# A change to a kernel

A Trainium2 kernel in raw Bass for eight cores. Each change is traced through the code before it is run; then its result is given, and at the end why.

## The inputs

From the reference program:

~~~python
D_MODEL = 1024
BATCH = 16
SEQ = 2048
DEPTH = 1
D_FF = 2816
N_HEADS = 8
QK_NOPE_DIM = 64
QK_ROPE_DIM = 32
QK_HEAD_DIM = QK_NOPE_DIM + QK_ROPE_DIM
V_HEAD_DIM = 64
Q_LORA_RANK = 384
KV_LORA_RANK = 256
CONV_DIM = 1024
CONV_WIDTH = 3
ROPE_THETA = 10000.0
Q_BLOCK = 128
NORM_EPS = 1e-6
ATTN_OUT_DIM = N_HEADS * V_HEAD_DIM
N_BRANCHES = 2
IN_SIZES = (Q_LORA_RANK, KV_LORA_RANK, QK_ROPE_DIM, CONV_DIM, CONV_DIM, CONV_DIM, D_MODEL, D_MODEL)
IN_DIM = sum(IN_SIZES)
IN_SPLITS = tuple(int(s) for s in np.cumsum(IN_SIZES)[:-1])
kernel_name = "hybrid_mla_shortconv_macaron_block"
def setup_inputs(seed: int = 0) -> dict:
    key = jax.random.key(seed)
    ks = jax.random.split(key, 32)
    def w(k, shape, fan_in):
        return jax.random.normal(k, shape, jnp.float32) * fan_in ** -0.5
    def gain(k, n):
        return 1.0 + 0.02 * jax.random.normal(k, (n,), jnp.float32)
    positions = jnp.broadcast_to(jnp.arange(SEQ, dtype=jnp.int32)[None, :], (BATCH, SEQ))
    return {
        "x": jax.random.normal(ks[0], (BATCH, SEQ, D_MODEL), jnp.float32),
        "positions": positions,
        "ffn1_norm": gain(ks[1], D_MODEL),
        "ffn1_w_gate": w(ks[2], (D_MODEL, D_FF), D_MODEL),
        "ffn1_w_up": w(ks[3], (D_MODEL, D_FF), D_MODEL),
        "ffn1_w_down": w(ks[4], (D_FF, D_MODEL), D_FF),
        "mix_norm": gain(ks[5], D_MODEL),
        "w_in": w(ks[6], (D_MODEL, IN_DIM), D_MODEL),
        "gate_bias": 0.01 * jax.random.normal(ks[7], (N_BRANCHES * D_MODEL,), jnp.float32),
        "q_a_norm": gain(ks[8], Q_LORA_RANK),
        "w_uq": w(ks[9], (Q_LORA_RANK, N_HEADS * QK_HEAD_DIM), Q_LORA_RANK),
        "kv_a_norm": gain(ks[10], KV_LORA_RANK),
        "w_uk": w(ks[11], (KV_LORA_RANK, N_HEADS * QK_NOPE_DIM), KV_LORA_RANK),
        "w_uv": w(ks[12], (KV_LORA_RANK, N_HEADS * V_HEAD_DIM), KV_LORA_RANK),
        "q_head_norm": gain(ks[13], QK_HEAD_DIM),
        "k_head_norm": gain(ks[14], QK_HEAD_DIM),
        "w_proj_attn": w(ks[15], (ATTN_OUT_DIM, D_MODEL), ATTN_OUT_DIM),
        "conv_w": w(ks[16], (CONV_WIDTH, CONV_DIM), CONV_WIDTH),
        "w_proj_conv": w(ks[17], (CONV_DIM, D_MODEL), CONV_DIM),
        "w_out": w(ks[18], (D_MODEL, D_MODEL), D_MODEL),
        "ffn2_norm": gain(ks[19], D_MODEL),
        "ffn2_w_gate": w(ks[20], (D_MODEL, D_FF), D_MODEL),
        "ffn2_w_up": w(ks[21], (D_MODEL, D_FF), D_MODEL),
        "ffn2_w_down": w(ks[22], (D_FF, D_MODEL), D_FF),
    }
~~~

## The kernel

This version passes the check below. Parts that the changes do not touch are left out, as marked.

~~~python
import math
import numpy as np
import concourse.bass as bass
import concourse.mybir as mybir
from concourse.bass_utils import run_bass_kernel_spmd
F32 = mybir.dt.float32
BF16 = mybir.dt.bfloat16
I32 = mybir.dt.int32
AF = mybir.ActivationFunctionType
ALU = mybir.AluOpType
AX = mybir.AxisListType
NCORES = 8
S = 2048
D = 1024
DFF = 2816
NH = 8
# ... lines 17 to 19 left out
TOK = 4096
G = 512
TPG = G // 128
NG = TOK // G
GPS = S // G
NTILE = TOK // 128
NFC = DFF // 128
NPAIR = NFC // 2
UNIT = 1024
NU = TOK // UNIT
UT = UNIT // 128
# ... lines 31 to 94 left out
    for (n, F) in plan:
# ... lines 96 to 127 left out
CONV0 = 4
# ... lines 129 to 131 left out
GBLK = {"P1": (0, 0), "P2": (1, 1), "P6": (5, 2), "P7": (2, 4), "P5": (4, 3), "P4": (3, 6), "P3": (6, 5)}
DORD = ("P1", "P2", "P6", "P5", "P7", "P3", "P4")
DBLK = {"P1": 0, "P2": 1, "P6": 2, "P5": 3, "P7": 4, "P3": 5, "P4": 6}
DBANKS = {"A": (1, 6), "B": (5, 4), "C": (2, 0)}
DCHAIN = {"P1": "A", "P2": "B", "P6": "A", "P5": "C", "P7": "A", "P3": "C", "P4": "A"}
GP = 2 * NU * NPAIR
DP = 2 * NU * 4
# ... lines 139 to 145 stand in the diff
def ring_order(plan):
    off = {"xc": 1024, "gc": 0, "gb": 2048, "ga": 1536, "gt": 2560, "wa": 1024, "wc": 0}
    order, first = [], {}
    for s in plan:
        if s[0] not in DENSE or s[3] != 1 or s[0] == "po" and s[2] % TPG:
# ... lines 151 to 158 left out
def weave(*streams):
    items = []
    for k, st in enumerate(streams):
        total = sum(c for c, _ in st) or 1.0
        at = 0.0
        for n, (c, steps) in enumerate(st):
            items.append((at / total, k, n, steps))
            at += c
    items.sort(key=lambda x: x[:3])
    return [s for it in items for s in it[3]]
# ... lines 169 to 188 left out
def qkv_stream(g):
    t0 = g * TPG
    out = [(0.5, ([("CSL", g)] if g else []) + [("CS", g), ("F", t0)])]
    for tt in range(TPG):
        t = t0 + tt
        if tt + 1 < TPG:
            out.append((1.0, [("F", t + 1)]))
        out.append((1.0, [("MQ", t)]))
        out.append((1.0, [("MK", t)]))
        out.append((1.0, [("B", t)]))
    return out
def dense_tile(kind, g, c):
    return [(0.5, [(kind, g, c, 0)]), (0.5, [(kind, g, c, 1)])]
def conv_stream(g, c0, c1):
    out = []
    for c in range(c0, c1):
        for kind in ("xc", "gc", "gb"):
            out += dense_tile(kind, g, c)
    return out
# ... lines 208 to 220 left out
    return [("HT", g, tt) for tt in range(TPG)]
def load_h(g):
    return [(1.0, [s]) for s in load_steps(g)]
def ffn_unit(fu):
    first, last = fu % NU == 0, fu % NU == NU - 1
# ... lines 226 to 235 stand in the diff
                p.append(("M1", fu - 1, 3, 1))
# ... lines 237 to 283 stand in the diff
    for n in range(UT):
        p.append(("NA", n))
        p.append(("NB", n))
        if n:
            p.append(("NC", n - 1))
# ... lines 289 to 296 stand in the diff
            fill = proj_stream(g - 1) + conv_stream(g, 0, 1) + outp_stream(g - 1) + conv_stream(g, 1, 8)
        else:
            fill = conv_stream(g, CONVP if g else CONV0, 8)
        nxt = qkv_stream(g + 1) + [(2.0, [])] if gi < GPS - 1 else []
        side = []
        if gi and g + 2 < NG:
# ... lines 303 to 312 stand in the diff
            p += weave(proj_stream(g) + conv_stream(g + 1, 0, CONVP) + outp_stream(g), qkv_stream(g + 1) + [(1.0, [])],
                       [(16.0, [])] + load_h(g + 3))
    p += [("HB", NU, k) for k in range(UT)] + [("LD", NU, 0)]
    p += weave(proj_stream(NG - 1) + outp_stream(NG - 1), [(1.0, []), (1.0, [("TS", NU)])])
    for fu in range(NU, 2 * NU):
# ... lines 318 to 320 left out
def PE_COUNT(s):
# ... lines 322 to 325 left out
    return {"G1": 56, "DP": 77, "F": 16, "MQ": 6, "MK": 4, "S": 1, "AV": 1}.get(s[0], 0)
# ... lines 327 to 336 left out
class Queue:
    def __init__(self, e, sem):
        self.e = e
        self.sem = sem
        self.past = {}
    def wait_ge(self, name, val):
        if val > self.past.get(name, 0):
# ... lines 344 to 350 stand in the diff
    nc = bass.Bass("TRN2", target_bir_lowering=False, dynamic_dma_scratch_size=6144)
    woff = {}
    o = 0
    for n, F in weight_plan():
        woff[n] = (o, F)
        o += F
# ... lines 357 to 359 left out
    for n, F in mix_plan():
        moff[n] = (o, F)
        o += F
    MTOT = o
    x_d = nc.dram_tensor("x", [TOK, D], F32, kind="ExternalInput").ap()
    pos_d = nc.dram_tensor("pos", [128, NTILE], I32, kind="ExternalInput").ap()
# ... lines 366 to 369 left out
    out_d = nc.dram_tensor("out", [TOK, D], F32, kind="ExternalOutput").ap()
    x1_d = nc.dram_tensor("x1s", [TOK, D], F32).ap()
    x2_d = nc.dram_tensor("x2s", [TOK, D], F32).ap()
    xh_d = nc.dram_tensor("xhs", [TOK, D], BF16).ap()
    xf_d = nc.dram_tensor("xfs", [TOK, D], BF16).ap()
    cs_d = nc.dram_tensor("css", [128, 2, NTILE * 16], F32).ap()
    wm_d = nc.dram_tensor("wms", [128, MTOT], BF16).ap()
    names = list(SEMS)
    for pre, k in (("xin", UT), ("xr", 4), ("xs", 4), ("xo", 4), ("xq", 4), ("ring", NRING), ("slot", 4), ("wd", 3), ("xm", 2),
                   ("ht", 3), ("tl", 2), ("csr", 2)):
        names += [f"{pre}{i}" for i in range(k)]
    sem = {n: nc.alloc_semaphore(n) for n in names}
# ... lines 382 to 385 left out
    cur = [(nc.sbuf_base + 31) // 32 * 32]
    def mk(name, shape, dt):
        nb = (2 if dt == BF16 else 4) * math.prod(shape)
        t = nc.alloc_sbuf_tensor_at(name, [128] + list(shape), dt, offset=cur[0])
        cur[0] = (cur[0] + nb + 31) // 32 * 32
        assert cur[0] <= HI, (name, cur[0], HI)
        return t
# ... lines 393 to 400 left out
    lms = mk("lms", [2, 8], F32)
    lrl = mk("lrl", [2, 8], F32)
    lr2 = mk("lr2", [2, 8], F32)
# ... lines 404 to 407 left out
    krt = mk("krt", [64], F32)
    kro = mk("kro", [2, 32], F32)
    carry = mk("carry", [8, 2], F32)
    dscr = [mk(f"dscr{i}", [1032], F32) for i in range(2)]
    msq = mk("msq", [2, 8], F32)
    mrr = mk("mrr", [2, 8], F32)
    R0 = cur[0]
    def at(pos):
        cur[0] = R0 + pos
    KB = 1024
    A_HB, A_SLOT, A_ACT, A_WD, A_SROT, A_TMP, A_GM = 0, 28 * KB, 56 * KB, 100 * KB, 177 * KB, 188 * KB, 202 * KB
    assert R0 + 206 * KB <= HI, (R0, HI)
# ... lines 420 to 422 left out
    assert cur[0] == R0 + A_ACT
    act = mk("act", [4, NPAIR, 512], BF16)
    wdT = mk("wdT", [7, NPAIR, 512], BF16)
    assert cur[0] == R0 + A_SROT
    srot = [mk(f"srot{i}", [NPAIR, 128], BF16) for i in range(4)]
    tmp = [[mk(f"tmp{'gu'[x]}{k}", [512], F32) for x in range(2)] for k in range(3)]
    sg = mk("sg", [512], F32)
    assert cur[0] == R0 + A_GM
    growm = mk("growm", [D], F32)
    xr = []
    for i in (2, 3):
        at(A_SLOT + i * 7 * KB)
        xr.append(mk(f"xr{i}", [D], F32)[:])
    xr += [b[:, 0:D] for b in dscr]
    xm_lo = []
    for i in (2, 3):
        at(A_SLOT + i * 7 * KB + 4 * KB)
        xm_lo.append(mk(f"xm{i}", [D], BF16))
    xm_hi = []
    for i in (2, 3):
        at(A_ACT + (i * NPAIR + 9) * KB)
        xm_hi.append(mk(f"xmh{i}", [D], BF16))
    at(A_WD)
    xin0 = [mk(f"xin0_{i}", [D], F32) for i in range(UT)]
    xn0 = [mk(f"xn0_{i}", [D], BF16) for i in range(UT)]
# ... lines 448 to 461 stand in the diff
    CQ = mk("CQ", [TPG, 128], F32)
    glat = mk("glat", [640], F32)
# ... lines 464 to 477 stand in the diff
    at(A_ACT)
    KTg = [None] + [mk(f"KT{i}", [TPG, NH, 128], BF16) for i in range(1, GPS)]
    Vg = [None] + [mk(f"V{i}", [TPG, 4, 192], BF16) for i in range(1, GPS)]
    xo.append(mk("xo1", [G], F32))
    assert cur[0] <= R0 + A_WD
    at(A_WD)
    hT = [None, mk("hT1", [8, G], BF16), None]
    at(A_WD + 11 * KB)
# ... lines 486 to 492 left out
    assert cur[0] <= R0 + A_SROT
    at(A_WD + 8 * KB)
    xo.append(mk("xo2", [G], F32))
    assert cur[0] <= R0 + A_WD + 11 * KB
# ... lines 497 to 499 left out
    assert cur[0] <= R0 + A_TMP
# ... lines 501 to 504 left out
    at(A_TMP + 12 * KB)
    xo.append(mk("xo3", [G], F32))
    assert cur[0] <= R0 + A_GM
# ... lines 508 to 511 left out
        return banks[:, i, :]
    def KTt(st):
        return KTg[st // TPG][:, st % TPG]
    def Vt(st):
        return Vg[st // TPG][:, st % TPG]
# ... lines 517 to 525 stand in the diff
        return n // UT + 1
    def xm_of(j, h):
        return (xm_hi if j == 3 else xm_lo)[h]
    def xr_of(j, h):
        return xr[2 * (j % 2) + h]
# ... lines 531 to 553 left out
    T1 = T1b[:].rearrange("p (h d) -> p h d", h=NH)
    q2 = banks[:, QBANK:QBANK + 2, :].rearrange("p a (h d) -> p (a h) d", d=128)
    def tensor_program(e):
# ... lines 557 to 559 left out
        def dense_bank(kind, g, c, half):
            t = tile_no[kind, g, c]
            if half == 0 or kind == "wa":
                if t < 3:
                    q.wait_ge("ds", 7 * DP // 2)
# ... lines 565 to 568 left out
        for s in plan:
            kind = s[0]
            if kind == "NC":
                n = s[1]
                q.wait_ge("ident", 16)
                q.wait_ge("nxn", n + 1)
# ... lines 575 to 578 left out
            elif kind == "G1":
# ... lines 580 to 593 left out
                for name, x in PORD:
# ... lines 595 to 621 left out
                    wa, hb = GBLK[name]
# ... lines 623 to 625 left out
                    i.then_inc(sem["pp"], 1)
# ... lines 627 to 662 left out
                    i.then_inc(sem["dp"], 1)
# ... lines 664 to 680 left out
                i.then_inc(sem["la"], 1)
                for k in range(8):
                    i = e.matmul(bk(VBANK)[:, 0:320], lhsT=h[:, k, tsl], rhs=wlat[:, k, 384:704], start=k == 0, stop=k == 7)
                i.then_inc(sem["lb"], 1)
# ... lines 685 to 734 left out
            elif kind in DENSE:
# ... lines 736 to 738 left out
                if half == 0 or kind == "wa":
# ... lines 740 to 750 left out
                    elif kind == "po" and c == 0:
                        q.wait_ge("mrg", 8 * (g + 1))
                for k in range(4) if kind == "wa" else range(4 * half, 4 * half + 4):
                    last = k == (3 if kind == "wa" else 7)
# ... lines 755 to 762 left out
                    i = e.matmul(b, lhsT=l_, rhs=r_, start=k == 0, stop=last)
                if half:
                    i.then_inc(sem[kind], 1)
    def scalar_program(e):
        q = Queue(e, sem)
        def scratch(what, g, c):
            k = chunk_no[what, g, c]
            if k < 2:
                q.wait_ge(f"xs{2 + k}", 16 * NG)
                q.wait_ge("mxn", NTILE)
            else:
# ... lines 774 to 777 left out
                else:
                    q.wait_ge("mrg", 8 * pg + pc + 1)
            return dscr[k % 2]
        for s in plan:
            kind = s[0]
            if kind == "NA":
                n = s[1]
# ... lines 785 to 793 stand in the diff
                d = 4 * fu + j
                q.wait_ge("ds", 7 * d + 6 + h)
                q.wait_ge(f"xm{h}", 16 * d)
                e.activation(out=xm_of(j, h)[:], in_=xr_of(j, h), func=AF.Square, scale=1.0 / 32.0,
                             accum_out=msq[:, h, 0:1]).then_inc(sem["msq"], 1)
            elif kind == "RS":
                j = s[1]
                q.wait_ge("rope", 8 * (j + 1) - 1)
                e.activation(out=dscr[0][:, 0:512] if j else dscr[0][:, 512:1024], in_=dscr[1][:, 0:512], func=AF.Sin).then_inc(sem["rope"], 1)
            elif kind == "G1":
                _, fu, c = s
                m = NPAIR * fu + c
                if fu == NU and c == 0:
                    q.wait_ge("at", 4 * NG)
                for x in range(2):
                    q.wait_ge("pp", pp(m, "P1", x))
                    q.wait_ge("mp", 2 * (m - 1) + 1)
                    e.activation(out=tmp[0][x][:], in_=gbank(c, "P1", x), func=AF.Copy).then_inc(sem["cp"], 1)
                q.wait_ge("pp", pp(m, "P6", 0))
                q.wait_ge("md", 2 * m)
                e.activation(out=tmp[1][0][:], in_=gbank(c, "P6", 0), func=AF.Copy).then_inc(sem["cp"], 1)
                q.wait_ge("ad", 6 * m + 1)
                e.activation(out=tmp[0][0][:], in_=tmp[0][0][:], func=AF.Silu).then_inc(sem["si"], 1)
                q.wait_ge("pp", pp(m, "P6", 1))
                e.activation(out=tmp[1][1][:], in_=gbank(c, "P6", 1), func=AF.Copy).then_inc(sem["cp"], 1)
            elif kind == "G2":
                _, fu, c = s
                m = NPAIR * fu + c
                for x in range(2):
                    q.wait_ge("pp", pp(m, "P7", x))
                    q.wait_ge("mp", 2 * m)
                    e.activation(out=tmp[2][x][:], in_=gbank(c, "P7", x), func=AF.Copy).then_inc(sem["cp"], 1)
                q.wait_ge("ad", 6 * m + 3)
                e.activation(out=tmp[2][0][:], in_=tmp[2][0][:], func=AF.Silu).then_inc(sem["si"], 1)
                q.wait_ge("pp", pp(m, "P4", 0))
                if fu == NU and c == 0:
                    q.wait_ge("xq3", 16 * 2 * NG)
                e.activation(out=sg[:], in_=gbank(c, "P4", 0), func=AF.Silu).then_inc(sem["si"], 1)
            elif kind == "G3":
                _, fu, c = s
                m = NPAIR * fu + c
                q.wait_ge("ad", 6 * m + 5)
                e.activation(out=tmp[1][0][:], in_=tmp[1][0][:], func=AF.Silu).then_inc(sem["si"], 1)
            elif kind == "F":
                t = s[1]
                b = t % 2
                q.wait_ge("q5a", t + 1)
                q.wait_ge("lms", t - 1)
                q.wait_ge("lsq", 3 * t)
                e.activation(out=junk[:, 0:384], in_=bk(QBANK)[:, 0:384], func=AF.Square, scale=isq,
                             accum_out=lac[:, b, 0:1]).then_inc(sem["lsq"], 1)
                q.wait_ge("krt", t + 1)
                e.activation(out=junk[:, 384:640], in_=bk(VBANK)[:, 0:256], func=AF.Square, scale=isk,
                             accum_out=lac[:, b, 1:2]).then_inc(sem["lsq"], 1)
                e.activation(out=junk[:, 640:672], in_=bk(VBANK)[:, 256:288], func=AF.Square, scale=ish,
                             accum_out=lac[:, b, 2:3]).then_inc(sem["lsq"], 1)
# ... lines 850 to 854 left out
            elif kind == "MK":
# ... lines 856 to 859 left out
                e.activation(out=SQk, in_=bk(QBANK).rearrange("p (h d) -> p h d", h=NH), func=AF.Square,
                             scale=ish).then_inc(sem["sqk"], 1)
# ... lines 862 to 893 left out
    def vector_program(e):
        q = Queue(e, sem)
        def slot_sums(q, e, fu, c, x):
            r0 = 4 * (2 * (NPAIR * fu + c) + x)
            w = slots[(2 * c + x) % 4]
            q.wait_ge(f"slot{(2 * c + x) % 4}", slot_no(fu, c))
            if c == 1 and fu:
                q.wait_ge(f"xm{x}", 16 * (4 * min(fu, NU) - 1))
            e.tensor_tensor(out=w[:, 4], in0=w[:, 2], in1=w[:, 3], op=ALU.add).then_inc(sem["ss"], 1)
            q.wait_ge("ss", r0 + 1)
            e.tensor_tensor(out=w[:, 5], in0=w[:, 4], in1=w[:, 0], op=ALU.subtract).then_inc(sem["ss"], 1)
            e.tensor_tensor(out=w[:, 2], in0=w[:, 0], in1=w[:, 2], op=ALU.subtract).then_inc(sem["ss"], 1)
            q.wait_ge("ss", r0 + 2)
            e.tensor_tensor(out=w[:, 6], in0=w[:, 1], in1=w[:, 5], op=ALU.subtract).then_inc(sem["ss"], 1)
        def token_sum(q, e, fu, k):
            if fu == 0:
                q.wait_ge("hc", UT)
            else:
                q.wait_ge("hb", 16 * UT * fu)
                q.wait_ge("pp", 14 * NPAIR * fu)
            q.wait_ge("ts", 4 * fu + (0, 1, 0, 2)[k])
            o, a, b = ((12, 16, 0), (8, 20, 12), (16, 20, 16), (24, 4, 8))[k]
            e.tensor_tensor(out=hB[:, o:o + 4], in0=hB[:, a:a + 4], in1=hB[:, b:b + 4], op=ALU.subtract).then_inc(sem["ts"], 1)
        def down_sum(q, e, fu, j, k):
            d = 4 * fu + j
            a = act[:, :, :, j * 128:(j + 1) * 128]
            s1, s2, s4 = (srot[(3 * j + n) % 4][:] for n in range(3))
            if k == 0:
                e.tensor_tensor(out=s1, in0=a[:, 2], in1=a[:, 3], op=ALU.add).then_inc(sem["dsm"], 1)
            elif k == 1:
                q.wait_ge("dsm", 4 * d + 1)
                if j:
                    q.wait_ge("dp", 7 * (d - 1) + 4)
                e.tensor_tensor(out=s2, in0=s1, in1=a[:, 0], op=ALU.subtract).then_inc(sem["dsm"], 1)
            elif k == 2:
                q.wait_ge("dsm", 4 * d + 1)
                e.tensor_tensor(out=a[:, 2], in0=a[:, 0], in1=a[:, 2], op=ALU.subtract).then_inc(sem["dsm"], 1)
            else:
                q.wait_ge("dsm", 4 * d + 2)
                if j:
                    q.wait_ge("dp", 7 * (d - 1) + 3)
                e.tensor_tensor(out=s4, in0=a[:, 1], in1=s2, op=ALU.subtract).then_inc(sem["dsm"], 1)
        def mix_norm(q, e, fu, j, h):
# ... lines 937 to 939 left out
            e.scalar_tensor_tensor(out=xm_of(j, h)[:], in0=xr_of(j, h), scalar=mrr[:, h, 0:1], in1=growm[:],
                                   op0=ALU.mult, op1=ALU.mult).then_inc(sem["mxn"], 1)
        for s in plan:
            kind = s[0]
            if kind == "NB":
                n = s[1]
# ... lines 946 to 951 stand in the diff
                n = s[1]
                q.wait_ge("ptr", n + 1)
                tv = bk(n).bitcast(BF16).rearrange("p (a b) -> p a b", a=8)
                p0 = 16 * (n // 4)
                e.tensor_copy(out=hB[:, p0:p0 + 8, (n % 4) * 128:(n % 4 + 1) * 128], in_=tv).then_inc(sem["hc"], 1)
            elif kind == "TS":
                for k in range(4):
                    token_sum(q, e, s[1], k)
                for x in range(2):
                    slot_sums(q, e, s[1], 0, x)
            elif kind == "M2":
                _, fu, j, h = s
                mix_norm(q, e, fu, j, h)
            elif kind == "WT":
                _, fu, k = s
                k0 = 4 * (NPAIR * (fu // NU) + k)
                q.wait_ge(f"wd{k % 3}", wd_no(fu, k))
                w = wdT[:, :, k, :]
                e.tensor_tensor(out=w[:, 3], in0=w[:, 4], in1=w[:, 0], op=ALU.subtract).then_inc(sem["wt"], 1)
                q.wait_ge("wt", k0 + 1)
                e.tensor_tensor(out=w[:, 2], in0=w[:, 5], in1=w[:, 3], op=ALU.subtract).then_inc(sem["wt"], 1)
                e.tensor_tensor(out=w[:, 4], in0=w[:, 5], in1=w[:, 4], op=ALU.subtract).then_inc(sem["wt"], 1)
                q.wait_ge("wt", k0 + 2)
                e.tensor_tensor(out=w[:, 6], in0=w[:, 1], in1=w[:, 2], op=ALU.subtract).then_inc(sem["wt"], 1)
            elif kind == "G1":
                _, fu, c = s
                m = NPAIR * fu + c
                for x in range(2):
                    t = tmp[0][x][:]
                    q.wait_ge("pp", pp(m, "P2", x))
                    q.wait_ge("cp", 6 * m + 1 + x)
                    e.tensor_tensor(out=t, in0=t, in1=gbank(c, "P2", x), op=ALU.add).then_inc(sem["ad"], 1)
            elif kind == "G2":
                _, fu, c = s
                m = NPAIR * fu + c
                for x in range(2):
                    t = tmp[2][x][:]
                    q.wait_ge("pp", pp(m, "P5", x))
                    q.wait_ge("cp", 6 * m + 5 + x)
                    e.tensor_tensor(out=t, in0=t, in1=gbank(c, "P5", x), op=ALU.add).then_inc(sem["ad"], 1)
                    if x == 0 and c + 1 < NPAIR:
                        slot_sums(q, e, fu, c + 1, 0)
            elif kind == "G3":
                _, fu, c = s
                m = NPAIR * fu + c
                t = tmp[1][0][:]
                q.wait_ge("pp", pp(m, "P3", 0))
                q.wait_ge("cp", 6 * m + 3)
                e.tensor_tensor(out=t, in0=t, in1=gbank(c, "P3", 0), op=ALU.add).then_inc(sem["ad"], 1)
                q.wait_ge("pp", pp(m, "P4", 1))
                q.wait_ge("si", 4 * m + 3)
                if fu and c == 0:
                    q.wait_ge("dp", 28 * fu)
                if c == 9:
                    for h in range(2):
                        q.wait_ge(f"xm{h}", 16 * 4 * min(fu, NU))
                e.tensor_tensor(out=act[:, 1, c, :], in0=sg[:], in1=gbank(c, "P4", 1), op=ALU.mult).then_inc(sem["md"], 1)
                t = tmp[1][1][:]
                q.wait_ge("pp", pp(m, "P3", 1))
                q.wait_ge("cp", 6 * m + 4)
                e.tensor_tensor(out=t, in0=t, in1=gbank(c, "P3", 1), op=ALU.add).then_inc(sem["ad"], 1)
                q.wait_ge("ad", 6 * m + 6)
                q.wait_ge("si", 4 * m + 4)
                e.tensor_tensor(out=act[:, 2, c, :], in0=tmp[1][0][:], in1=t, op=ALU.mult).then_inc(sem["md"], 1)
                if c + 1 < NPAIR:
                    slot_sums(q, e, fu, c + 1, 1)
# ... lines 1018 to 1027 stand in the diff
                d = 4 * fu + j
                x1, x2 = xr_of(j, 0), xr_of(j, 1)
                for n, name in enumerate(DORD):
                    x = x2 if name in ("P5", "P7", "P4") else x1
                    hf = slice(0, 512) if name in ("P1", "P2", "P4") else slice(512, 1024)
# ... lines 1033 to 1038 left out
                    if name in ("P2", "P7"):
                        q.wait_ge("ds", 7 * d + n)
                    elif name == "P3":
                        q.wait_ge("ds", 7 * d + 3)
                    q.wait_ge("dp", 7 * d + n + 1)
                    e.scalar_tensor_tensor(out=x[:, hf], in0=bk(DBANKS[DCHAIN[name]][j % 2]), scalar=0.5, in1=x[:, hf],
                                           op0=ALU.mult, op1=ALU.add).then_inc(sem["ds"], 1)
                    if j < 3 and 3 <= n < 6:
# ... lines 1047 to 1057 stand in the diff
                _, j, part = s
                r0 = 8 * j
                posi = dscr[1][:, 512:512 + NTILE].bitcast(I32)
                posf = dscr[1][:, 544:544 + NTILE]
                tA, tB = dscr[0][:, 0:512], dscr[1][:, 0:512]
                tC, tK = dscr[0][:, 512:1024], dscr[1][:, 512:1024]
# ... lines 1064 to 1066 left out
                if j == 0 and part == 0:
# ... lines 1068 to 1071 left out
                    e.tensor_tensor(out=tA.rearrange("p (t f) -> p t f", f=16),
                                    in0=posf[:, :, None].broadcast_to([128, NTILE, 16]),
                                    in1=par[:, None, P_INVF:P_INVF + 16].broadcast_to([128, NTILE, 16]),
# ... lines 1075 to 1080 left out
                if part == 0:
                    e.tensor_scalar(out=tB, in0=tA, scalar1=0.0 if j else 0.5 * math.pi, scalar2=None, op0=ALU.add).then_inc(sem["rope"], 1)
                    q.wait_ge("rope", r0 + 1)
                    e.tensor_scalar(out=tC.bitcast(I32), in0=tB, scalar1=1.0 / TWO_PI, scalar2=None, op0=ALU.mult).then_inc(sem["rope"], 1)
                    q.wait_ge("rope", r0 + 2)
                    e.tensor_copy(out=tK, in_=tC.bitcast(I32)).then_inc(sem["rope"], 1)
                else:
                    q.wait_ge("rope", r0 + 3)
                    e.scalar_tensor_tensor(out=tB, in0=tK, scalar=-C1, in1=tB, op0=ALU.mult, op1=ALU.add).then_inc(sem["rope"], 1)
                    q.wait_ge("rope", r0 + 4)
                    e.scalar_tensor_tensor(out=tB, in0=tK, scalar=-C2, in1=tB, op0=ALU.mult, op1=ALU.add).then_inc(sem["rope"], 1)
                    q.wait_ge("rope", r0 + 5)
# ... lines 1093 to 1099 left out
            elif kind == "WLAT":
                q.wait_ge("setd", 5)
                q.wait_ge("pp", 14 * GP // 2)
                e.tensor_copy(out=CQ[:, :, 0:64], in_=gqn[:, None, :].broadcast_to([128, TPG, 64])).then_inc(sem["setd"], 1)
            elif kind == "CS":
# ... lines 1105 to 1107 left out
                for dst, base in ((CQ[:, :, 64:128], P_GQR), (ckr[:, g % 2], P_GKR)):
                    for j in range(2):
                        e.tensor_tensor(
                            out=dst[:, :, 32 * j:32 * j + 32].rearrange("p t (a f) -> p t a f", a=2),
                            in0=cs[g % 2][:, j, :].rearrange("p (t f) -> p t f", f=16)[:, :, None, :].broadcast_to([128, TPG, 2, 16]),
                            in1=par[:, None, base + 32 * j:base + 32 * j + 32].rearrange("p t (a f) -> p t a f", a=2).broadcast_to([128, TPG, 2, 16]),
                            op=ALU.mult).then_inc(sem["ck"], 1)
            elif kind == "F":
# ... lines 1116 to 1125 stand in the diff
                e.tensor_tensor(out=qk5[b][:, 0:384], in0=bk(QBANK)[:, 0:384], in1=glat[:, 0:384], op=ALU.mult).then_inc(sem["q5a"], 1)
                q.wait_ge("lb", t + 1)
                e.tensor_tensor(out=qk5[b][:, 384:640], in0=bk(VBANK)[:, 0:256], in1=glat[:, 384:640], op=ALU.mult).then_inc(sem["q5b"], 1)
                q.wait_ge("ck", 4 * (g + 1))
                q.wait_ge("kro", t)
                e.tensor_tensor(out=krt[:], in0=bk(VBANK)[:, 256:320], in1=ckr[:, g % 2, tt, :], op=ALU.mult).then_inc(sem["krt"], 1)
            elif kind == "MQ":
# ... lines 1133 to 1136 left out
                e.tensor_tensor(out=T1, in0=q2, in1=CQ[:, t % TPG, None, :].broadcast_to([128, NH, 128]), op=ALU.mult).then_inc(sem["t1"], 1)
# ... lines 1138 to 1160 left out
            elif kind == "gc" and s[3]:
                _, g, c, _ = s
                sx = dscr[chunk_no["conv", g, c] % 2]
# ... lines 1164 to 1205 left out
    def gpsimd_program(e):
        q = Queue(e, sem)
        pieces = mix_plan()
        for s in plan:
# ... lines 1210 to 1214 left out
            elif kind == "NA":
# ... lines 1216 to 1221 left out
                q.wait_ge("nxn", n - 1)
                e.tensor_tensor(out=rr[:, b, 0:1], in0=ssq[:, b, 1:2], in1=nhalf[:, 0:1], op=ALU.pow).then_inc(sem["nrr"], 1)
            elif kind == "M1":
# ... lines 1225 to 1229 left out
                q.wait_ge("mxn", n - 1)
                e.tensor_tensor(out=mrr[:, b, 0:1], in0=msq[:, b, 1:2], in1=nhalf[:, 0:1], op=ALU.pow).then_inc(sem["mrr"], 1)
            elif kind == "LD":
                _, fu, c = s
                m = NPAIR * fu + c
                off = woff[f"f{fu // NU + 1}w{c}"][0]
                for x in range(2):
                    sl = (2 * c + x) % 4
                    if c >= 2:
# ... lines 1239 to 1245 stand in the diff
                    elif fu and c == 0:
                        q.wait_ge("pp", 14 * NPAIR * fu)
                    elif fu:
                        q.wait_ge(f"xs{x}", 16 * 2 * fu)
                        if fu < NU:
                            q.wait_ge("mxn", 8 * (fu - 1) + 5 + x)
                    e.dma_start(out=slots[sl][:, 0:4, :].rearrange("p a n -> p (a n)"),
                                in_=ws_d[:, off + 2048 * x:off + 2048 * x + 2048]).then_inc(sem[f"slot{sl}"], 16)
            elif kind == "WD":
                _, fu, k = s
                off = woff[f"f{fu // NU + 1}d{k}"][0]
                if k == 0:
                    if fu == 0:
                        q.wait_ge("hc", UT)
                    else:
                        q.wait_ge("po", 8 * NG)
                        for i in range(4):
                            q.wait_ge(f"xq{i}", 16 * 2 * NG)
                if k >= 3:
                    q.wait_ge("wt", 4 * (NPAIR * (fu // NU) + k - 2))
# ... lines 1266 to 1268 left out
            elif kind == "G1":
                _, fu, c = s
                m = NPAIR * fu + c
                q.wait_ge("si", 4 * m + 1)
                q.wait_ge("ad", 6 * m + 2)
                if fu and c == 0:
                    q.wait_ge("dp", 28 * fu)
                e.tensor_tensor(out=act[:, 0, c, :], in0=tmp[0][0][:], in1=tmp[0][1][:], op=ALU.mult).then_inc(sem["mp"], 1)
            elif kind == "G2":
                _, fu, c = s
                m = NPAIR * fu + c
                q.wait_ge("si", 4 * m + 2)
                q.wait_ge("ad", 6 * m + 4)
                if c == 9:
                    for h in range(2):
                        q.wait_ge(f"xm{h}", 16 * 4 * min(fu, NU))
                e.tensor_tensor(out=act[:, 3, c, :], in0=tmp[2][0][:], in1=tmp[2][1][:], op=ALU.mult).then_inc(sem["mp"], 1)
            elif kind == "CAST":
                i = s[1]
                nm, F = pieces[i]
                off, mo = woff[nm][0], moff[nm][0]
                e.dma_start(out=wm_d[:, mo:mo + F], in_=ws_d[:, off:off + F]).then_inc(sem["cast" if i < 10 else "castb"], 16)
            elif kind == "ONES":
                q.wait_ge("dp", 7 * DP // 2)
                for h in range(2):
                    q.wait_ge(f"xm{h}", 16 * NTILE // 2)
                for i in range(GPS):
                    e.memset(Vg[i][:, :, :, 64:128], 1.0).then_inc(sem["ones"], 1)
# ... lines 1297 to 1301 left out
                e.tensor_tensor(out=kro[:, b, :], in0=krt[:, 0:32], in1=krt[:, 32:64], op=ALU.add).then_inc(sem["kro"], 1)
                q.wait_ge("lsq", 3 * t + 3)
                q.wait_ge("hm", 2 * (t - 1))
                e.tensor_scalar(out=lms[:, b, 0:3], in0=lac[:, b, 0:3], scalar1=EPS, scalar2=1.0, op0=ALU.add, op1=ALU.mult).then_inc(sem["lms"], 1)
# ... lines 1306 to 1308 left out
                e.tensor_tensor(out=lrl[:, b, 0:2], in0=lms[:, b, 0:2], in1=nhalf[:, 0:2], op=ALU.pow).then_inc(sem["lrl"], 1)
                q.wait_ge("lrl", t + 1)
                e.tensor_tensor(out=lr2[:, b, 0:2], in0=lrl[:, b, 0:2], in1=lrl[:, b, 0:2], op=ALU.mult).then_inc(sem["lr2"], 1)
# ... lines 1312 to 1381 left out
            elif kind == "wc" and s[3]:
                _, g, c, _ = s
                sx = dscr[chunk_no["proj", g, c] % 2]
# ... lines 1385 to 1388 left out
                e.tensor_tensor(out=mrgT[:, c, :], in0=sx[:, 0:512], in1=sx[:, 512:1024], op=ALU.add).then_inc(sem["mrg"], 1)
    def sync_program(e):
# ... lines 1391 to 1393 left out
        def store_norm(fu, j, h):
            q.wait_ge("mxn", 2 * (4 * fu + j) + h + 1)
            r0 = tile_of(fu, j, h) * 128
            e.dma_start(out=xh_d[r0:r0 + 128, :], in_=xm_of(j, h)[:]).then_inc(sem[f"xm{h}"], 16)
        def load_ring(r):
            kind, g, c, nm, off, F = ring_list[r]
            q.wait_ge("cast" if nm.startswith("conv") else "castb", 160)
            if r < NRING:
                q.wait_ge("dp", 7 * DP // 2 - 4)
# ... lines 1403 to 1406 left out
            e.dma_start(out=ring[r % NRING][:, 0:F], in_=wm_d[:, mo:mo + F]).then_inc(sem[f"ring{r % NRING}"], 16)
        def load_xo(g, j):
            tt, hf = j % TPG, j // TPG
            if g == 0 and j < 4:
                for k in range(4):
                    q.wait_ge(f"xs{k}", 16 * NG)
                for k in range(2):
                    q.wait_ge(f"xm{k}", 16 * NTILE // 2)
            q.wait_ge(f"xq{j % 4}", 16 * (2 * g + j // 4))
            r0 = (g * TPG + tt) * 128
            e.dma_start(out=xo[j % 4][:], in_=x1_d[r0:r0 + 128, hf * 512:(hf + 1) * 512]).then_inc(sem[f"xo{j % 4}"], 16)
        for s in plan:
            kind = s[0]
            if kind == "LD" and s[1:] == (0, 0):
                e.dma_start(out=par[:], in_=par_d[:, :]).then_inc(sem["par"], 16)
                e.dma_start(out=growm[:], in_=row_d[0:1, D:2 * D].broadcast_to([128, D])).then_inc(sem["growm"], 16)
# ... lines 1423 to 1434 stand in the diff
                            q.wait_ge(f"tl{k}", 16 * NTILE // 2)
                        q.wait_ge("tk", 16 * NTILE)
# ... lines 1437 to 1446 stand in the diff
                if n % UT == 0:
                    g0 = 0 if n < UT * NU else 2 * D
                    e.dma_start(out=grow_of(n)[:], in_=row_d[0:1, g0:g0 + D].broadcast_to([128, D])).then_inc(sem["grow"], 16)
            elif kind == "NB" and s[1] >= UT:
# ... lines 1451 to 1461 stand in the diff
                    q.wait_ge("t1", NTILE)
                    q.wait_ge("q5b", NTILE)
                    q.wait_ge("ck", 4 * NG)
                p0 = 16 * (tt // 4)
                r0 = (n % NTILE) * 128
                e.dma_start_transpose(out=hB[:, p0:p0 + 8, (tt % 4) * 128:(tt % 4 + 1) * 128],
                                      in_=xf_d[r0:r0 + 128, :]).then_inc(sem["hb"], 16)
            elif kind == "HT":
                _, g, tt = s
                n = g * TPG + tt
                q.wait_ge(f"xm{n % UT // 4}", 16 * (4 * (n // UT) + n % 4 + 1))
                if g < 3:
                    q.wait_ge("dp", 7 * DP // 2 - (0 if g else 6))
# ... lines 1475 to 1478 left out
            elif kind == "M2":
                _, fu, j, h = s
                store_norm(fu, j, h)
            elif kind == "POS":
                e.dma_start(out=dscr[1][:, 512:512 + NTILE].bitcast(I32), in_=pos_d[:, :]).then_inc(sem["pos"], 16)
            elif kind == "RS":
                j = s[1]
                q.wait_ge("rope", 8 * (j + 1))
                e.dma_start(out=cs_d[:, j, :], in_=dscr[0][:, 0:512] if j else dscr[0][:, 512:1024]).then_inc(sem["cswb" if j else "cswa"], 16)
            elif kind == "XR":
                _, fu, j = s
                for h in range(2):
                    r = 2 * (j % 2) + h
                    tile = tile_of(fu, j, h)
                    if j == 0:
                        q.wait_ge("pp", 14 * (NPAIR * fu + 10))
                    else:
# ... lines 1496 to 1502 stand in the diff
                        q.wait_ge("mrg", 8 * NG)
                    src = x_d if fu < NU else x2_d
                    e.dma_start(out=xr_of(j, h), in_=src[tile * 128:(tile + 1) * 128, :]).then_inc(sem[f"xr{r}"], 16)
            elif kind == "ST":
# ... lines 1507 to 1510 left out
                for h in range(2):
                    r = 2 * (j % 2) + h
                    tile = tile_of(fu, j, h)
                    q.wait_ge("ds", 7 * (4 * fu + j) + 6 + h)
                    dst = x1_d if fu < NU else out_d
                    e.dma_start(out=dst[tile * 128:(tile + 1) * 128, :], in_=xr_of(j, h)).then_inc(sem[f"xs{r}"], 16)
            elif kind == "WLAT":
                q.wait_ge("cast", 160)
                q.wait_ge("pp", 14 * GP // 2)
                mo, F = moff["lat"]
                e.dma_start(out=wlat[:].rearrange("p k n -> p (k n)"), in_=wm_d[:, mo:mo + F]).then_inc(sem["wl0"], 16)
                mo, F = moff["uqkv"]
                e.dma_start(out=wuq[:], in_=wm_d[:, mo:mo + F]).then_inc(sem["wl1"], 16)
                e.dma_start(out=glat[:], in_=row_d[0:1, 3 * D:3 * D + 640].broadcast_to([128, 640])).then_inc(sem["glat"], 16)
            elif kind == "RL":
                load_ring(s[1])
            elif kind == "CSL":
# ... lines 1528 to 1530 left out
                q.wait_ge("ck", 4 * (g - 1))
                e.dma_start(out=cs[g % 2][:], in_=cs_d[:, :, g * TPG * 16:(g + 1) * TPG * 16]).then_inc(sem[f"csr{g % 2}"], 16)
            elif kind == "F":
                t = s[1]
                b = t % 2
                q.wait_ge("q5a", t + 1)
                q.wait_ge("q5b", t + 1)
                q.wait_ge("uv", t - 1)
                e.dma_start_transpose(out=lt5[b][:], in_=qk5[b][:]).then_inc(sem[f"tl{b}"], 16)
# ... lines 1540 to 1552 left out
            elif kind in DENSE and s[3]:
# ... lines 1554 to 1556 left out
                if kind == "po":
                    q.wait_ge("ox", 8 * g + c + 1)
                    r0 = (g * TPG + c % TPG) * 128
# ... lines 1560 to 1611 left out
~~~

## The check

Each version is built for the chip and then run in the instruction-level simulator with its race detector on. The run must end, and the outputs must be finite and agree with the reference within bounds. A version can fail by a data race, a semaphore race, a deadlock, NaN or inf, wrong values, a read of memory that it has not written, or a refusal by the build. The simulator fills memory that was never written with NaN and refuses most reads of bytes that still belong to an earlier tile.

## Change 1, to the kernel above

~~~diff
--- before.py
+++ after.py
@@ -139,7 +139,7 @@
 def pp(m, name, x):
     return 14 * m + PORD.index((name, x)) + 1
 def xf_no(n):
-    return n - UT + 1
+    return (n - UT) // 2 + 1
 def heads_of(g):
     return NH * (4 * (g % GPS) + 4)
 STEP0 = [sum(heads_of(k) for k in range(g)) for g in range(NG + 1)]
@@ -226,10 +226,12 @@
     f1 = fu < NU
     p = []
     for c in range(NPAIR):
-        if 1 <= c + 1 < NPAIR:
+        if c + 1 < NPAIR:
             p.append(("LD", fu, c + 1))
         if first:
             p += [("WD", fu, k) for k in ((8, 9) if c == 8 else (10,) if c == 9 else (c,) if c < 8 else ())]
+        if fu == NU - 1 and c % 2:
+            p.append(("CAST", 15 + c // 2))
         p.append(("G1", fu, c))
         if f1 and not first and c < 2:
             if c == 0:
@@ -237,47 +239,46 @@
             p.append(("M2", fu - 1, 3, c))
         if first and c > 0:
             p += [("WT", fu, k) for k in ((9, 10) if c == 10 else (c - 1,))]
+        n0 = UT * (fu + 1)
         if not last and 2 <= c < 2 + UT:
-            p.append(("NB", UT * (fu + 1) + c - 2))
-        if fu == 0:
-            if c == 1:
+            p.append(("NA", n0 + c - 2))
+        if not last and 3 <= c < 3 + UT:
+            p.append(("NB", n0 + c - 3))
+        if not last:
+            p += [("XL", n0 + k) for k in ((c - 1,) if 1 <= c < 3 else (c - 1,) if 3 <= c < 1 + UT else ())]
+        if fu == NU - 1:
+            if c == 2:
                 p.append(("POS",))
-            if c in (3, 4, 5, 6):
-                p.append(("RP", (c - 3) // 2, (c - 3) % 2))
-            if c in (5, 7):
-                p.insert(-1 if c == 5 else len(p), ("RS", (c - 5) // 2))
+            if 4 <= c < 8:
+                p.append(("RP", (c - 4) // 2, c % 2))
+            if c in (6, 8):
+                p.insert(-1 if c == 6 else len(p), ("RS", (c - 6) // 2))
         p.append(("G2", fu, c))
-        if not last and 1 <= c < 1 + UT:
-            p.append(("NA", UT * (fu + 1) + c - 1))
-        if not last and c < UT:
-            p.append(("XL", UT * (fu + 1) + c))
         if c == NPAIR - 1:
             p += [("XR", fu, 0), ("XR", fu, 1)]
         p.append(("G3", fu, c))
     p.append(("DS", fu))
-    if not last:
-        p.append(("LD", fu + 1, 0))
     for j in range(4):
-        if f1:
+        if fu < NU - 1:
             p += [("CAST", i) for i in CASTS[fu][j]]
-        if fu == NU - 1 and j == 1:
-            p += [("WLAT",), ("CSL", 0)]
+        if j == 2 and not last:
+            p.append(("LD", fu + 1, 0))
         p.append(("DP", fu, j))
+        if j in (1, 2):
+            p.append(("XR", fu, j + 1))
+        if not last:
+            p += [("HB", fu + 1, k) for k in range(3 * j, min(3 * j + 3, UT))]
+        if fu == NU - 1 and j == 2:
+            p += [("WLAT",), ("CSL", 0), ("CS", 0)]
         if fu == NU - 1 and j == 3:
             p += load_steps(0) + [("RL", r) for r in range(NRING)]
-        if not last and j < 2:
-            p += [("HB", fu + 1, 4 * j + k) for k in range(4)]
-        if 1 <= j and j + 1 < 4:
-            p.append(("XR", fu, j + 1))
         p.append(("ST", fu, j))
         if f1:
             p.append(("M1", fu, j, 0))
             if j < 3 or last:
                 p.append(("M1", fu, j, 1))
-    if f1 and last:
-        p += [("M2", fu, 3, 0), ("M2", fu, 3, 1)]
     return p
-CASTS = [[[0, 1], [2, 3], [4], []], [[5, 6], [7, 8], [9], []], [[10, 11], [12, 13], [14], []], [[15, 16], [17, 18], [19], []]]
+CASTS = [[[5 * u], [5 * u + 1, 5 * u + 2], [5 * u + 3], [5 * u + 4]] for u in range(3)]
 def make_plan():
     p = [("SETUP",)]
     p += [("XL", n) for n in range(UT)] + [("LD", 0, 0)]
@@ -289,8 +290,9 @@
     p += [("NC", UT - 1), ("TS", 0)]
     for fu in range(NU):
         p += ffn_unit(fu)
+    p += [("F", 0), ("M2", NU - 1, 3, 0), ("M2", NU - 1, 3, 1)]
+    p += weave(conv_stream(0, 0, CONV0), qkv_stream(0)[1:], [(2.0, [])] + load_h(1) + load_h(2) + [(2.0, [])])
     p.append(("ONES",))
-    p += weave(conv_stream(0, 0, CONV0), qkv_stream(0), [(2.0, [])] + load_h(1) + load_h(2) + [(2.0, [])])
     for g in range(NG):
         gi = g % GPS
         if gi:
@@ -303,10 +305,10 @@
             side = [(6.0, [])] + load_h(g + 2) + [(1.0, [])]
         elif g == NG - 1:
             n0 = UT * NU
-            side = [(1.0, [("XL", n0)])]
+            side = [(1.0, [("XL", n0), ("XL", n0 + 1)])]
             for k in range(UT):
                 side.append((1.0, [("NA", n0 + k)]))
-                side.append((1.0, [("NB", n0 + k)] + ([("XL", n0 + k + 1)] if k + 1 < UT else [])))
+                side.append((1.0, [("NB", n0 + k)] + ([("XL", n0 + k + 2)] if k + 2 < UT else [])))
             side.append((1.0, []))
         p += weave(([] if gi else [(8.0, [])]) + attn_stream(g), fill, nxt, side)
         if gi == GPS - 1 and g < NG - 1:
@@ -344,7 +346,7 @@
             self.past[name] = val
             self.e.wait_ge(self.sem[name], val)
 SEMS = ("msq mms mrr mxn growm par ident trib glat pos cswa cswb grow nsq nms nrr nxn ptr hc rope setd hgb nh "
-        "pp cp ad si md mp ss ts dp ds dsm xf hb wt cast castb ones ck la lb lsq q5a q5b krt kro lms lrl lr2 "
+        "pp cp ad si md mp ss ts dp ds dsm xf0 xf1 hb wt cast castb ones ck la lb lsq q5a q5b krt kro lms lrl lr2 "
         "uq uk uv sqq sqk vv t1 rq rk hm hr hq qf kf1 kf2 tq tk sc exp msk av acr xoc rec at "
         "xc gc gb ga gt wa wc po zx u tap cv cin cout tha thb ma mb mrg ox wl0 wl1").split()
 def build_program():
@@ -448,14 +450,13 @@
     grow0 = mk("grow0", [D], F32)
     ident = mk("identb", [128], BF16)
     at(A_SROT)
-    xin1 = mk("xin1", [D], F32)
-    xn1 = mk("xn1", [D], BF16)
+    xn1 = [mk(f"xn1_{i}", [D], BF16) for i in range(2)]
     grow1 = mk("grow1", [D], F32)
     at(A_SLOT)
-    xin2 = mk("xin2", [D], F32)
-    xn2 = mk("xn2", [D], BF16)
+    xin2 = [mk(f"xin2_{i}", [D], F32) for i in range(2)]
+    xn2 = [mk(f"xn2_{i}", [D], BF16) for i in range(2)]
     grow2 = mk("grow2", [D], F32)
-    assert cur[0] <= R0 + A_SLOT + 14 * KB
+    assert cur[0] <= R0 + A_SLOT + 21 * KB
     at(A_HB)
     wlat = mk("wlat", [8, LATW], BF16)
     wuq = mk("wuqkv", [5120], BF16)
@@ -464,14 +465,14 @@
     cs = [mk(f"cs{i}", [2, TPG * 16], F32) for i in range(2)]
     assert cur[0] <= R0 + A_SLOT
     at(A_SLOT)
+    ckr = mk("ckr", [2, TPG, 64], F32)
+    qk5 = [mk(f"qk5_{i}", [640], BF16) for i in range(2)]
+    lt5 = [mk(f"lt5_{i}", [5, 128], BF16) for i in range(2)]
+    junk = mk("junk", [768], BF16)
+    T1b = mk("T1", [1024], F32)
     SQ = mk("SQ", [1280], F32)
-    T1b = mk("T1", [1024], F32)
-    junk = mk("junk", [768], BF16)
     qf = mk("qf", [NH, 128], BF16)
     kf = mk("kf", [NH, 128], BF16)
-    qk5 = [mk(f"qk5_{i}", [640], BF16) for i in range(2)]
-    lt5 = [mk(f"lt5_{i}", [5, 128], BF16) for i in range(2)]
-    ckr = mk("ckr", [2, TPG, 64], F32)
     attnT = [mk("attnT0", [4, G], BF16)]
     xo = [mk("xo0", [G], F32)]
     assert cur[0] <= R0 + A_ACT
@@ -517,9 +518,10 @@
     def xin_of(n):
         if n < UT:
             return xin0[n][:], f"xin{n}", 16
-        return (xin2 if n // UT == NU else xin1)[:], "xin0", 16 * (n - UT + 2)
+        b = n % 2
+        return xin2[b][:] if n // UT == NU else dscr[b][:, 0:D], f"xin{b}", 16 * ((n - UT) // 2 + 2)
     def xn_of(n):
-        return xn0[n] if n < UT else (xn2 if n // UT == NU else xn1)
+        return xn0[n] if n < UT else (xn2 if n // UT == NU else xn1)[n % 2]
     def grow_of(n):
         return grow0 if n < UT else (grow2 if n // UT == NU else grow1)
     def grow_no(n):
@@ -785,9 +787,9 @@
                 xa, name, val = xin_of(n)
                 q.wait_ge(name, val)
                 q.wait_ge("nms", n - 1)
-                if n > UT:
-                    q.wait_ge("xf", 16 * xf_no(n - 1))
-                e.activation(out=xn_of(n)[:], in_=xa, func=AF.Square, scale=1.0 / 32.0,
+                if n >= UT:
+                    q.wait_ge("md", 2 * NPAIR * (n // UT - 1) + 2 * (n % UT + 2))
+                e.activation(out=sg[:].bitcast(BF16) if n >= UT and n // UT != NU else xn_of(n)[:], in_=xa, func=AF.Square, scale=1.0 / 32.0,
                              accum_out=ssq[:, n % 2, 0:1]).then_inc(sem["nsq"], 1)
             elif kind == "M1":
                 _, fu, j, h = s
@@ -946,6 +948,8 @@
                 xa, name, val = xin_of(n)
                 q.wait_ge("grow", 16 * grow_no(n))
                 q.wait_ge("nrr", n + 1)
+                if n >= UT + 2:
+                    q.wait_ge(f"xf{n % 2}", 16 * xf_no(n - 2))
                 e.scalar_tensor_tensor(out=xn_of(n)[:], in0=xa, scalar=rr[:, n % 2, 0:1], in1=grow_of(n)[:],
                                        op0=ALU.mult, op1=ALU.mult).then_inc(sem["nxn"], 1)
             elif kind == "NC":
@@ -1018,10 +1022,11 @@
             elif kind == "DS":
                 fu = s[1]
                 n = UT * (fu + 2) if fu % NU < NU - 1 else UT * (fu + 1)
-                q.wait_ge("xf", 16 * xf_no(n - 1))
+                for k in (n - 2, n - 1):
+                    q.wait_ge(f"xf{k % 2}", 16 * xf_no(k))
                 q.wait_ge("mp", 2 * NPAIR * (fu + 1))
                 q.wait_ge("md", 2 * NPAIR * (fu + 1))
-                for k in range(4):
+                for k in range(2):
                     down_sum(q, e, fu, 0, k)
             elif kind == "DP":
                 _, fu, j = s
@@ -1047,11 +1052,11 @@
                         down_sum(q, e, fu, j + 1, n - 3)
                         if n == 5:
                             down_sum(q, e, fu, j + 1, 3)
+                    if j == 0 and n < 2:
+                        down_sum(q, e, fu, 0, n + 2)
                     if fu % NU < NU - 1:
-                        if j == 2 and n == 0:
-                            token_sum(q, e, fu + 1, 0)
-                        elif j == 3 and n in (0, 3, 4):
-                            token_sum(q, e, fu + 1, {0: 1, 3: 2, 4: 3}[n])
+                        if j == 3 and n in (0, 2, 3, 4):
+                            token_sum(q, e, fu + 1, {0: 0, 2: 1, 3: 2, 4: 3}[n])
                         elif j == 3 and n >= 5:
                             slot_sums(q, e, fu + 1, 0, n - 5)
             elif kind == "RP":
@@ -1116,10 +1121,6 @@
                 t = s[1]
                 b = t % 2
                 g, tt = t // TPG, t % TPG
-                if t == 0:
-                    for h in range(2):
-                        q.wait_ge(f"xs{h}", 16 * NG)
-                        q.wait_ge(f"xm{h}", 16 * NTILE // 2)
                 q.wait_ge("glat", 16)
                 q.wait_ge("la", t + 1)
                 q.wait_ge(f"tl{b}", 16 * (t // 2))
@@ -1239,7 +1240,8 @@
                         q.wait_ge("pp", pp(m - 2, "P3", x))
                     elif fu == NU:
                         if c == 0:
-                            q.wait_ge("xf", 16 * xf_no(UT * (NU + 1) - 1))
+                            for k in range(2):
+                                q.wait_ge(f"xf{k}", 16 * xf_no(UT * (NU + 1) - 2 + k))
                         else:
                             q.wait_ge("wa", 8 * NG)
                             q.wait_ge("xq0", 16 * 2 * NG)
@@ -1423,12 +1425,10 @@
             elif kind == "XL":
                 n = s[1]
                 xa, name, val = xin_of(n)
-                if n >= UT:
-                    q.wait_ge("nxn", n)
                 if n >= UT * NU:
                     stored_x2(n % NTILE)
-                if n % UT == 0 and n:
-                    if n == UT * NU:
+                if n // UT == NU:
+                    if n % UT == 0:
                         q.wait_ge("uv", NTILE)
                         q.wait_ge("qf", NTILE)
                         for k in range(2):
@@ -1437,10 +1437,20 @@
                         q.wait_ge("tq", 16 * NTILE)
                         q.wait_ge("rk", NTILE)
                         q.wait_ge("lsq", 3 * NTILE)
-                    else:
-                        q.wait_ge("dp", 28 * (n // UT - 1))
-                        if n == UT * (NU + 1):
+                    elif n % UT > 1:
+                        q.wait_ge("nxn", n - 1)
+                elif n >= UT and n % UT < 2:
+                    u = n // UT - 1
+                    q.wait_ge("nxn", UT * (u + 1))
+                    q.wait_ge(f"xs{2 + n % 2}", 16 * 2 * u)
+                    q.wait_ge("mxn", min(NTILE, 8 * u - 1 + n % 2) if u else 0)
+                    if n % UT == 0:
+                        q.wait_ge("dp", 28 * u)
+                        if u == NU:
                             q.wait_ge("av", STEP0[NG])
+                            q.wait_ge("mrg", 8 * NG)
+                elif n >= UT:
+                    q.wait_ge("nxn", n - 1)
                 src = x2_d if n >= UT * NU else x_d
                 r0 = (n % NTILE) * 128
                 e.dma_start(out=xa, in_=src[r0:r0 + 128, :]).then_inc(sem[name], 16)
@@ -1451,11 +1461,11 @@
                 n = s[1]
                 q.wait_ge("nxn", n + 1)
                 r0 = (n % NTILE) * 128
-                e.dma_start(out=xf_d[r0:r0 + 128, :], in_=xn_of(n)[:]).then_inc(sem["xf"], 16)
+                e.dma_start(out=xf_d[r0:r0 + 128, :], in_=xn_of(n)[:]).then_inc(sem[f"xf{n % 2}"], 16)
             elif kind == "HB":
                 _, fu, tt = s
                 n = UT * fu + tt
-                q.wait_ge("xf", 16 * xf_no(n))
+                q.wait_ge(f"xf{n % 2}", 16 * xf_no(n))
                 q.wait_ge("pp", 14 * NPAIR * fu)
                 if fu == NU:
                     q.wait_ge("uv", NTILE)
@@ -1496,7 +1506,9 @@
                         q.wait_ge(f"xs{r}", 16 * (2 * fu + j // 2))
                         if fu <= NU and (fu or j > 1):
                             q.wait_ge("mxn", min(8 * NU, 8 * fu + 2 * (j - 2) + h + 1))
-                    if fu == 0 and j == 1:
+                        if j == 1 and fu % NU < NU - 1:
+                            q.wait_ge("nxn", UT * (fu + 2))
+                    if fu == NU - 1 and j == 1:
                         q.wait_ge("cswa", 16)
                         q.wait_ge("cswb", 16)
                     elif fu == NU and j == 1:
~~~

### Trace

1. Hunks in order.
   - `xf_no`: now counts per parity, for `xf0`/`xf1`.
   - `ffn_unit`: NA, NB and XL shift by chunk. POS, RP and RS move from unit 0 to unit 3 (`fu == NU - 1`, chunks 2, 4 to 7, 6 and 8). CAST 15 to 19 move to odd chunks of unit 3. LD, HB, XR and CS are re-placed among the DPs, and the final M2 pair moves out.
   - `make_plan`: F 0 and M2 come first, ONES after the weave; the side stream prefetches two XLs.
   - `SEMS`: `xf` is split.
   - SBUF: `xn1`, `xin2` and `xn2` are doubled; `xin1` is removed in favour of `dscr`; the A_SLOT attention buffers are reordered.
   - Scalar NA: the Square goes to `sg`, with an `md` wait. Vector NB: an `xf` wait.
   - DS/DP: down_sum 2 and 3 and the token sums move.
   - F: four waits at t = 0 are removed. LD, XL, NB and HB get new waits. XR gets a `nxn` wait, and the `cswa`/`cswb` wait moves to unit 3.

2. Space. `xn1` (2 x 2048) plus `grow1` (4096) is 8192 bytes from A_SROT, below the 11 KiB to A_TMP. `xin2` 8192 + `xn2` 4096 + `grow2` 4096 = 16384, under 21 KiB. A_SLOT: ckr 2048, qk5 to 4608, lt5 to 7168, junk to 8704, T1 to 12800, SQ to 17920, qf to 19968, kf to 22016, attnT to 26112, xo0 to 28160, under 28672. All fit.

3. Does the XL/NA/NB pipeline deadlock? Unit 0 loads n = 8 at c = 1, 9 at c = 2, 10 at c = 3, 15 at c = 8. XL 10 waits `nxn` 9, met by NB 8, which stands before it at c = 3. NB 15 is at c = 10. The NA 8 wait is `md` 2*11*0 + 2*2 = 4, raised by G3 of chunks 0 and 1, both before chunk 2. NA 15 waits `md` 18, met by chunk 8, and runs at c = 9. No cycle.

4. Is `sg` safe as the Square's scratch? It is [512] F32, so 1024 bf16 elements, enough for D. The reader of `sg` is vector G3, the first `md` increment of each chunk, and NA's wait covers the previous chunk's. The next write, in G2, follows scalar's wait for `ad` 6*m + 3; the vector add behind it waits `cp` 6*m + 5, from a scalar Copy issued after the Square, so the Square is complete. Closed.

5. Parity semaphores. n = 8 and 9 give `xf_no` 1, n = 10 gives 2. NB 10 waits `xf0` 16*xf_no(8) = 16 before overwriting `xn1[0]`. The next store on `xf0` is issued only after `nxn` 11, so only one store per semaphore is in flight. Closed.

6. `dscr` as xin. XL n = 16 (u = 1) waits `xs2` 32 and `mxn` 7. `xr[2]` is `dscr[0]`, used at j = 1 and 3: two stores per unit, so after unit 0 `xs2` is 32. This store is properly awaited. `mxn` for tile (0,3,0) is 2*3+0+1 = 7. XL 17 waits `xs3` 32 and `mxn` 8. XR(fu, 1) then waits `nxn` 8*(fu+2), so NB's last read of `dscr` precedes its load. Closed for units 0 to 2.

7. The same question for the new users of `dscr` in unit 3: POS and RP. POS is printed whole: `e.dma_start(out=dscr[1][:, 512:512 + NTILE].bitcast(I32), in_=pos_d[:, :])`, with no wait. In unit 0 nothing had used `dscr` before it. In unit 3 the previous user is `xr[3]` = `dscr[1][:, 0:1024]`: unit 2, j = 3, h = 1. That tile is read by M1 and M2(2,3,1), and by ST(2,3): `e.dma_start(out=dst[...], in_=xr_of(j, h)).then_inc(sem[f"xs{r}"], 16)` with r = 3. Columns 512 to 543 lie inside it.

8. Does something order POS behind the compute readers? M2(2,3,1) is at c = 1 of unit 3, and on sync `store_norm` waits `mxn` 2*11+1+1 = 24 before POS at c = 2. So the vector read, and the scalar Square before it, are done. That half closes.

9. Does something order POS behind the x1 store? Stores on `xs3` number two per unit, so completion of unit 2's is `xs3` = 96. The waits that could see it:
   - XL of unit 3's input waited only 16*2*2 = 64, in unit 2, and unit 3 emits no XL (`not last` is false).
   - XR(3,1) waits 16*(6+0) = 96, but it stands at c = 10, after POS on sync.
   - Of the `xs` semaphores, Gpsimd LD at c = 1 waits `xs0` and `xs1` only.
   - M1 waits `ds` and `xm`; M2 gives `mxn`, which says nothing about the x1 store.
   - `scratch` and `load_xo` wait later still.

   Both DMAs are issued from sync. The Trainium skill's DMA page states that completion is not FIFO per issuing engine and that two DMAs through one engine are not ordered; only the completion semaphore gives the order. So the POS write and the store's read of `dscr[1]` stay unordered.

10. RP in unit 3. At j = 0, part 0 the vector engine writes `posf` in `dscr[1]` and `tA` = `dscr[0][:, 0:512]`, while `xr[2]` = `dscr[0]` has unit 2's store on `xs2`. Some of RP's opening lines are left out, so a wait there cannot be settled. It could not guard the POS DMA, which RP follows through `pos`.

11. F's removed waits. F's `qk5`, `lt5` and `junk` now sit below 8704, in slots 0 and 1; `xr0` begins at 14336. So F itself no longer touches `xr` or `xm`. SQ (12800 to 17920) does overlap `xr[0]`. The scalar M1(3,h) wait `xm{h}` 16*15 covers the first 15 stores on each `xm{h}` before MQ, but `xs0` 128 is not seen in the printed lines. The MQ lines are left out, so this stays a secondary doubt.

12. CS 0 after DP(3,2) writes `ckr` at bytes 0 to 1023, in slot 0. The `dp` wait of the DP follows every gate matmul on the in-order TensorE, so slot 0 is dead. CSL's load needs the RS stores at c = 6 and 8, which come earlier. No deadlock shows.

13. Down sums. DS runs k = 0 and 1; k = 2 and 3 follow n = 0 and 1 of DP(fu,0), each after its `dp` wait. Whether the PE asks for them earlier in DORD depends on left-out lines; P1 and P2 are first in order, which fits the placement. The token sums are now all at DP 3, after HB 0 to 7 in the plan.

14. Weighing. The slot order, waits and counts are otherwise careful. The fault is the moved POS load, which inherits a buffer with an outstanding x1 store and carries no `xs3` wait. It is unordered on every schedule, even if in practice the store ends chunks earlier; a race detector that works from semaphores should report it, before the later SQ doubt. The forecast is a data race on `dscr`.

Verdict before the run: it fails with a data race (chance of passing: 14 in 100).

### Result

The version passed the check. It also gave the right result on a Trainium2 chip.

## Why change 1 passed

A near version failed with a semaphore race:

~~~text
SemaphoreRace: SP (I-33352) increments semaphore 199:xin0 from 16 to 32 and is not ordered after Activation (I-17512)'s wait for it >= 16, which can be met by SP (I-33341) (incremented it to 16) and also by this update: on hardware the wait may pass after either.
~~~

From that version to this one:

~~~diff
--- before.py
+++ after.py
@@ -264,7 +264,7 @@
         if j == 2 and not last:
             p.append(("LD", fu + 1, 0))
-        if j > 1:
-            p.append(("XR", fu, j))
         p.append(("DP", fu, j))
+        if j in (1, 2):
+            p.append(("XR", fu, j + 1))
         if not last:
             p += [("HB", fu + 1, k) for k in range(3 * j, min(3 * j + 3, UT))]
@@ -1442,4 +1442,5 @@
                 elif n >= UT and n % UT < 2:
                     u = n // UT - 1
+                    q.wait_ge("nxn", UT * (u + 1))
                     q.wait_ge(f"xs{2 + n % 2}", 16 * 2 * u)
                     q.wait_ge("mxn", min(NTILE, 8 * u - 1 + n % 2) if u else 0)
~~~

The most delicate spot is the first input prefetch, n = 8 and 9 in unit 0. The diff deletes `if n >= UT: q.wait_ge("nxn", n)`, which had protected it. With u = 0 the other new waits, `xs{2 + n % 2}`, `mxn` and `dp`, all ask for 0, and `Queue.wait_ge` issues nothing for 0. Only `q.wait_ge("nxn", UT * (u + 1))`, here `nxn` 8, remains.

`nxn` 8 comes from NB 7, whose `nrr` 8 wait stands after the Activation Squares of tiles 0 to 7. NA 0 has therefore passed its `xin0` >= 16 before XL 8 raises `xin0` to 32; `xin1` and XL 9 go the same way. The near version lacked that line. Its message names this pattern: SP takes `xin0` from 16 to 32, unordered after an Activation wait for >= 16. By the counts of `xin_of` this is NA 0 against XL 8. The other lines that differ only move the XR loads, which count on the `xr` semaphores and not on `xin0`.

The POS load is likely held by the ring, which no run shown here tests. The Trainium skill's DMA page says that within one queue of one SDMA engine a later descriptor's completion guarantees that earlier ones finished reading. It also gives trn2 HWDGE a fixed partition-to-engine split for 128-partition transfers, and the store and POS both span 128 partitions from SP.

The trace in hindsight. Step 9 went wrong: "So the POS write and the store's read of `dscr[1]` stay unordered." It took the page's ban on relying on queue order whole. The hazard is a read followed by a write, and the same passage says an earlier descriptor is guaranteed to have finished reading when a later one completes. Only the earlier write is left open. Both DMAs go out on SP over 128 partitions, so each partition likely uses the same ring. Step 14's "unordered on every schedule" falls with it. Step 9's counts, 96 and 64, are right.

Step 6 began its `dscr` test at n = 16 and no step tried the `XL` waits at n = 8, where every wait but `nxn` 8 has the value 0. That was the real edge, and the printed `XL` branch shows it.

Step 11's second doubt, SQ over `xr[0]`, is in the passing version too. No race was reported. `xs0` 128 does stand in the printed lines, in `load_xo`, which step 11 overlooked; its calls are left out, so the printed lines do not show which wait orders SQ.

To carry over. When a prefetch wait is rewritten per unit, evaluate each wait for the first unit, where counts of 0 issue nothing, and check the reused load semaphore against its oldest waiter. For two DMAs whose packets over one buffer share a ring, separate read-then-write from write-then-read before calling a race.
